# A change to a kernel

A Trainium2 kernel in Tile for eight cores. Each change is traced through the code before it is run; then its result is given, and at the end why.

## The inputs

From the reference program:

~~~python
D_MODEL = 2048
BATCH = 1
SEQ = 256
DEPTH = 2
N_MIXERS = 2
N_MOBA = (DEPTH + 1) // 2
N_RET = DEPTH // 2
MOBA_HEAD_DIM = 128
MOBA_HEADS = D_MODEL // MOBA_HEAD_DIM
MOBA_BLOCK = 256
MOBA_TOPK = 3
MOBA_Q_CHUNK = 32
ROPE_THETA = 10000.0
RET_HEADS = max(4, D_MODEL // 256)
RET_QK_DIM = D_MODEL // RET_HEADS
RET_V_DIM = 2 * D_MODEL // RET_HEADS
RET_CHUNK = 256
GN_EPS = 1e-5
FFN_DIM = 256 * ((8 * D_MODEL // 3 + 255) // 256)
CONV_WIDTH = 3
LN_EPS = 1e-5
DEEPNORM_ALPHA = (2 * DEPTH) ** 0.25
DEEPNORM_BETA = (8 * DEPTH) ** -0.25
PAD_MULT = math.lcm(MOBA_BLOCK, RET_CHUNK, MOBA_Q_CHUNK)
kernel_name = "moba_retnet_convffn_deepnorm_hybrid"
_drawn_inputs = setup_float32
def setup_float32(seed: int = 0) -> dict:
    key = jax.random.key(0)
    ks = jax.random.split(key, 14)
    D, F = D_MODEL, FFN_DIM
    nrm = lambda k, shape, scale: jax.random.normal(k, shape, jnp.float32) * scale
    return {
        "x": nrm(ks[0], (BATCH, SEQ, D), 1.0),
        "moba_wqkv": nrm(ks[1], (N_MOBA, D, 3 * D), D ** -0.5),
        "moba_wo": nrm(ks[2], (N_MOBA, D, D), D ** -0.5 * DEEPNORM_BETA),
        "ret_wq": nrm(ks[3], (N_RET, D, RET_HEADS * RET_QK_DIM), D ** -0.5),
        "ret_wk": nrm(ks[4], (N_RET, D, RET_HEADS * RET_QK_DIM), D ** -0.5),
        "ret_wv": nrm(ks[5], (N_RET, D, RET_HEADS * RET_V_DIM), D ** -0.5),
        "ret_wg": nrm(ks[6], (N_RET, D, RET_HEADS * RET_V_DIM), D ** -0.5),
        "ret_wo": nrm(ks[7], (N_RET, RET_HEADS * RET_V_DIM, D),
                      (RET_HEADS * RET_V_DIM) ** -0.5 * DEEPNORM_BETA),
        "ffn_w_in": nrm(ks[8], (DEPTH, D, 2 * F), D ** -0.5),
        "ffn_conv_w": nrm(ks[9], (DEPTH, CONV_WIDTH, 2 * F), CONV_WIDTH ** -0.5),
        "ffn_conv_b": nrm(ks[10], (DEPTH, 2 * F), 0.01),
        "ffn_w_out": nrm(ks[11], (DEPTH, F, D), F ** -0.5 * DEEPNORM_BETA),
        "ln_g": 1.0 + nrm(ks[12], (DEPTH, 2, D), 0.02),
        "ln_b": nrm(ks[13], (DEPTH, 2, D), 0.02),
    }
def setup_float32(seed=0):
    import zlib
    import numpy as np
    out = dict(_drawn_inputs(seed))
    spreads = {}
    factors = {'ffn_conv_b': 8.0}
    for name, (base, spread) in spreads.items():
        noise = np.random.default_rng([zlib.crc32(name.encode()), seed]).standard_normal(out[name].shape)
        drawn = base * np.exp(spread * noise) if base else spread * noise
        out[name] = __import__('jax').numpy.asarray(drawn.astype(out[name].dtype))
    for name, factor in factors.items():
        out[name] = (out[name] * factor).astype(out[name].dtype)
    return out
def setup_inputs():
    return {k: jnp.asarray(v).astype(jnp.bfloat16) for k, v in setup_float32(0).items()}
~~~

## The kernel

This version passes the check below.

~~~python
import ml_dtypes
import numpy as np
from concourse import mybir
import concourse.bass as bass
BF = mybir.dt.bfloat16
F32 = mybir.dt.float32
ACTF = mybir.ActivationFunctionType
ALU = mybir.AluOpType
AX = mybir.AxisListType
GROUPS = [list(range(8))]
D = 2048
FFN = 5632
FC = FFN // 8
ALPHA = 4.0 ** 0.25
NEG = -1.0e30
def input_shard_spec():
    s = ("core_a", "core_b", "hbm")
    return {
        "moba_wo": (None, s, None),
        "ret_wq": (None, None, s),
        "ret_wk": (None, None, s),
        "ret_wv": (None, None, s),
        "ret_wg": (None, None, s),
        "ret_wo": (None, s, None),
        "ffn_w_out": (None, s, None),
    }
def _tables():
    pos = np.arange(256, dtype=np.float32)
    invm = np.float32(10000.0) ** (-np.arange(0, 128, 2, dtype=np.float32) / np.float32(128))
    am = (pos[:, None] * invm[None, :]).astype(np.float32).T
    cm, sm = np.cos(am), np.sin(am)
    cos_m = np.concatenate([cm, cm], 0)
    sin_m = np.concatenate([-sm, sm], 0)
    invr = np.float32(10000.0) ** (-np.arange(0, 256, 2, dtype=np.float32) / np.float32(256))
    ar = (pos[:, None] * invr[None, :]).astype(np.float32).T
    rope = np.stack([cos_m, sin_m, np.cos(ar), np.sin(ar)], 1).astype(np.float32)
    i = np.arange(128)
    mask = np.where(i[None, :] <= i[:, None], 0.0, NEG).astype(np.float32)
    tok = (((i[:, None] % 32) // 8) == (np.arange(32)[None, :] // 8)).astype(np.float32) / 2048.0
    misc = np.concatenate([mask, tok], 1).astype(np.float32)
    ident = np.eye(128).astype(ml_dtypes.bfloat16)
    lg = np.log1p(-np.exp2(-5.0 - np.arange(8, dtype=np.float32))).astype(np.float32)
    n = np.arange(256, dtype=np.float32)
    m = np.arange(128, dtype=np.float32)
    diff = n[None, :] - m[:, None]
    dec = np.where(diff[None] >= 0, np.exp(np.maximum(diff, 0.0)[None] * lg[:, None, None]), 0.0)
    dec = (dec / 16.0).astype(np.float32).reshape(8 * 128, 256)
    return rope, misc, dec, ident
def kernel(tc, ins, outs):
    nc = tc.nc
    x = ins["x"]
    out = outs[0]
    rope_np, misc_np, dec_np, id_np = _tables()
    rope_d = nc.inline_tensor(rope_np)
    misc_d = nc.inline_tensor(misc_np)
    dec_d = nc.inline_tensor(dec_np)
    id_d = nc.inline_tensor(id_np)
    pid = nc.sync.partition_id()
    sync_dep = mybir.DependencyInfo(mybir.DependencyClass.Sync, mybir.DependencyReason.DATA)
    from contextlib import ExitStack
    es = ExitStack()
    with es:
        cst = es.enter_context(tc.sbuf_pool(name="cst", bufs=1))
        wp = es.enter_context(tc.sbuf_pool(name="wp", bufs=1))
        wk = es.enter_context(tc.sbuf_pool(name="wk", bufs=2))
        ex = es.enter_context(tc.sbuf_pool(name="ex", bufs=2))
        ps1 = es.enter_context(tc.psum_pool(name="ps1", bufs=3))
        ps3 = es.enter_context(tc.psum_pool(name="ps3", bufs=3))
        psm = es.enter_context(tc.psum_pool(name="psm", bufs=2))
        chain = []
        lim = [800 * 1024]
        def load(dst, src, small=False):
            i = nc.sync.dma_start(out=dst, in_=src)
            if small:
                return i
            size = 2
            for n in dst.shape:
                size *= n
            tot = size
            for prev, sz in reversed(chain):
                tot += sz
                if tot > lim[0]:
                    tc.add_manual_dep(i.ins, prev.ins.name, sync_dep, reason="dma throttle")
                    break
            chain.append((i, size))
            return i
        xn = [ex.tile([128, D], BF, name=f"xn{h}", tag="b4", bufs=6) for h in range(2)]
        misc = cst.tile([128, 160], F32, name="misc")
        ident = cst.tile([128, 128], BF, name="ident")
        rope = cst.tile([128, 4, 256], F32, name="rope")
        dec = cst.tile([128, 256], F32, name="dec")
        nc.scalar.dma_start(out=ident[:], in_=id_d[:])
        load(xn[0][:, 0:1024], x[0, 0:128, 0:1024])
        nc.scalar.dma_start(out=misc[:], in_=misc_d[:])
        load(xn[0][:, 1024:2048], x[0, 0:128, 1024:2048])
        def w4(name, tag="w4"):
            return wp.tile([128, 2048], BF, name=name, tag=tag, bufs=12 if tag == "w4" else 6)
        def load_rows(ap, name, rows, cols, dyn=None, tag="w4"):
            per = 2048 // cols
            tiles = []
            for k0 in range(0, rows // 128, per):
                t = w4(f"{name}{k0}", tag)
                tv = t[:].rearrange("p (k c) -> p k c", k=per)
                csl = slice(0, cols) if dyn is None else bass.ds(dyn, cols)
                if per > 1:
                    hp = per // 2 if dyn is not None else per // 4
                    for j in range(per // hp):
                        r0 = (k0 + j * hp) * 128
                        load(tv[:, j * hp:(j + 1) * hp, :], ap[r0:r0 + hp * 128, csl].rearrange("(k p) c -> p k c", p=128))
                else:
                    for j in range(4):
                        load(tv[:, 0, j * 512:(j + 1) * 512], ap[k0 * 128:(k0 + 1) * 128, j * 512:(j + 1) * 512])
                tiles.append(tv)
            def acc(k, c0, c1):
                return tiles[k // per][:, k % per, c0:c1]
            return acc
        wqkv = ins["moba_wqkv"][0]
        aq = load_rows(wqkv, "mq", D, 256, pid * 256)
        nc.scalar.dma_start(out=rope[:, 0:2, 0:128], in_=rope_d[:, 0:2, 0:128])
        load(xn[1][:, 0:1024], x[0, 128:256, 0:1024])
        load(xn[1][:, 1024:2048], x[0, 128:256, 1024:2048])
        ak = load_rows(wqkv, "mk", D, 256, pid * 256 + 2048)
        av = load_rows(wqkv, "mv", D, 256, pid * 256 + 4096)
        load(rope[:, 0:2, 128:256], rope_d[:, 0:2, 128:256], small=True)
        awo = load_rows(ins["moba_wo"][0], "mo", 256, 2048)
        hown = []
        for h in range(2):
            t = wk.tile([128, 256], BF, name=f"xo{h}", tag=f"lnhb{h}")
            load(t[:], x[0, bass.ds(pid * 16 + h * 128, 16), :].rearrange("t (c f) -> (t c) f", c=8), small=True)
            hown.append(t)
        lnt = {}
        def load_ln(i, j):
            for nm in ("g", "b"):
                t = cst.tile([128, 256], BF, name=f"ln{nm}{i}{j}", tag=f"ln{nm}", bufs=4)
                src = ins["ln_" + nm][i, j, :].rearrange("(c f) -> c f", c=8).unsqueeze(0).broadcast_to([16, 8, 256])
                load(t[:], src, small=True)
                lnt[(nm, i, j)] = t
        load_ln(0, 0)
        def load_conv(l):
            st = cst.tile([4, 2, FC], BF, name=f"cst{l}", tag="cstage")
            cw = ins["ffn_conv_w"][l].rearrange("q (g f) -> q g f", g=2)
            cb = ins["ffn_conv_b"][l].rearrange("(g f) -> g f", g=2)
            load(st[0:3, :, :], cw[:, :, bass.ds(pid * FC, FC)], small=True)
            load(st[3:4, :, :], cb[:, bass.ds(pid * FC, FC)].unsqueeze(0), small=True)
            return st
        cstage = [load_conv(0), None]
        SPL = [(0, 384), (384, 704)]
        def load_ffn(l):
            wi = ins["ffn_w_in"][l]
            tiles = {}
            for ci, (c0, c1) in enumerate(SPL):
                w = c1 - c0
                for kk in range(0, 16, 4):
                    for gi in range(2):
                        t = wp.tile([128, 4, w], BF, name=f"wi{l}_{ci}_{kk}_{gi}", tag=f"wi{ci}", bufs=8)
                        for q in range(0, 4, 2):
                            r0 = (kk + q) * 128
                            load(t[:, q:q + 2, :], wi[r0:r0 + 256, bass.ds(pid * FC + gi * FFN + c0, w)].rearrange("(k p) c -> p k c", p=128))
                        tiles[(ci, kk // 4, gi)] = t
            return tiles
        def load_wout(l):
            wo = ins["ffn_w_out"][l]
            ts = []
            for k in range(6):
                n = 128 if k < 5 else 64
                t = wp.tile([128, 2048], BF, name=f"wo{l}_{k}", tag="wo", bufs=6)
                for j in range(4):
                    load(t[0:n, j * 512:(j + 1) * 512], wo[k * 128:k * 128 + n, j * 512:(j + 1) * 512])
                ts.append(t)
            return ts
        wi0 = load_ffn(0)
        lim[0] = 900 * 1024
        wo0 = load_wout(0)
        load_ln(0, 1)
        load(rope[:, 2:4, :], rope_d[:, 2:4, :])
        load(dec[:], dec_d[bass.ds(pid * 128, 128), :], small=True)
        rq = load_rows(ins["ret_wq"][0], "rq", D, 256)
        rk = load_rows(ins["ret_wk"][0], "rk", D, 256)
        rv = load_rows(ins["ret_wv"][0], "rv", D, 512)
        rg = load_rows(ins["ret_wg"][0], "rg", D, 512)
        load_ln(1, 0)
        cstage[1] = load_conv(1)
        load_ln(1, 1)
        rwo = load_rows(ins["ret_wo"][0], "ro", 512, 2048, tag="wo")
        wi1 = load_ffn(1)
        wo1 = load_wout(1)
        mask = misc[:, 0:128]
        tokm = misc[:, 128:160]
        nhalf = cst.tile([128, 1], F32, name="nhalf")
        nc.gpsimd.memset(nhalf[:], -0.5)
        def conv_consts(l):
            p = psm.tile([128, 11, 4], BF, name="cps", tag="m")
            st = cstage[l]
            for gi in range(2):
                for i in range(5):
                    nc.tensor.transpose(p[:, gi * 5 + i, :], st[0:4, gi, i * 128:(i + 1) * 128], ident[0:4, 0:4])
                nc.tensor.transpose(p[gi * 64:gi * 64 + 64, 10, :], st[0:4, gi, 640:704], ident[0:4, 0:4])
            t = cst.tile([128, 11, 4], F32, name=f"cw{l}")
            nc.vector.tensor_copy(t[:], p[:])
            return t
        xT = [ex.tile([128, 16, 128], BF, name=f"xT{h}", tag="b4", bufs=6) for h in range(2)]
        def make_xT(h):
            for g in range(0, 16, 8):
                p = psm.tile([128, 8, 128], BF, name="xtp", tag="m")
                for k in range(8):
                    nc.tensor.transpose(p[:, k, :], xn[h][:, (g + k) * 128:(g + k + 1) * 128], ident[:])
                nc.vector.tensor_copy(xT[h][:, g:g + 4, :], p[:, 0:4, :])
                nc.scalar.copy(xT[h][:, g + 4:g + 8, :], p[:, 4:8, :])
        def reduce_scatter(part):
            m = ex.tile([128, 256], BF, name="rsm")
            with tc.collective(replica_groups=GROUPS, shared_outs=[m[:]], shared_ins=[part[:]], sems=1) as cc:
                (r,) = cc.sems
                n = cc.remote_dma_broadcast_einops(
                    m[:], part[:], remote_sem=r, reduce="R (S t) (c f) -> S (t c) f", op=ALU.add,
                    sizes={"S": 8, "t": 16, "c": 8, "f": 256})
                cc.wait_inc(r, n, acquire=[m[:]], acquire_for_writing=[part[:]])
            return m
        def all_gather(src, dst, pat, sizes=None):
            with tc.collective(replica_groups=GROUPS, shared_outs=[dst], sems=1) as cc:
                (r,) = cc.sems
                n = cc.remote_dma_broadcast_einops(dst, src, remote_sem=r, repeat=pat, sizes=sizes)
                cc.wait_inc(r, n, acquire=[dst])
        def exchange(i, j, h, mode, box):
            m = reduce_scatter(box["part", h])
            yield
            if mode == "out":
                dst = ex.tile([128, 2048], BF, name="fin", tag="b4", bufs=6)
                pat, sizes = "R (t c) f -> S (R t) (c f)", {"R": 8, "t": 16, "c": 8, "f": 256}
            else:
                dst = ex.tile([128, 8, 256], BF, name=f"hT{h}", tag="b4", bufs=6)
                pat, sizes = "R p f -> S p R f", None
            with tc.collective(replica_groups=GROUPS, shared_outs=[dst[:]], sems=1) as cc:
                (r,) = cc.sems
                s = wk.tile([128, 2], F32, name="lns")
                z = wk.tile([128, 2, 32], F32, name="lnz")
                y = wk.tile([128, 256], F32, name="lny")
                nc.vector.scalar_tensor_tensor(y[:], hown[h][:], ALPHA, m[:], op0=ALU.mult, op1=ALU.add, accum_out=s[:, 0:1])
                sq = wk.tile([128, 256], BF, name="lnsq")
                nc.scalar.activation(sq[:], y[:], ACTF.Square, accum_out=s[:, 1:2])
                nc.vector.tensor_scalar(z[:, 0, :], tokm, s[:, 0:1], None, op0=ALU.mult)
                nc.vector.tensor_scalar(z[:, 1, :], tokm, s[:, 1:2], 1e-5 / 32, op0=ALU.mult, op1=ALU.add)
                zt = wk.tile([128, 2, 32], F32, name="lnzt")
                nc.vector.transpose(zt[:].rearrange("p a b -> p (a b)"), z[:].rearrange("p a b -> p (a b)"))
                rr = wk.tile([128, 2], F32, name="lnrr")
                nc.vector.tensor_reduce(rr[:], zt[:], axis=AX.X, op=ALU.add)
                v = wk.tile([128, 1], F32, name="lnv")
                nc.vector.scalar_tensor_tensor(v[:], rr[:, 0:1], rr[:, 0:1], rr[:, 1:2], op0=ALU.mult, op1=ALU.subtract)
                nc.vector.tensor_scalar(v[:], v[:], -1.0, 1e-5, op0=ALU.mult, op1=ALU.max)
                rs = wk.tile([128, 1], F32, name="lnr")
                nc.gpsimd.tensor_tensor(rs[:], v[:], nhalf[:], op=ALU.pow)
                n1 = wk.tile([128, 256], F32, name="lnn")
                nc.vector.scalar_tensor_tensor(n1[:], y[:], rr[:, 0:1], lnt[("g", i, j)][:], op0=ALU.subtract, op1=ALU.mult)
                yield
                hb = wk.tile([128, 256], BF, name="lnhb", tag=f"lnhb{h}")
                nc.vector.scalar_tensor_tensor(hb[:], n1[:], rs[:], lnt[("b", i, j)][:], op0=ALU.mult, op1=ALU.add)
                hown[h] = hb
                if mode == "out":
                    src = hb
                else:
                    yield
                    p = psm.tile([128, 2, 16, 8], BF, name="lntp", tag="m")
                    for s2 in range(2):
                        nc.tensor.transpose(p[:, s2].rearrange("p t c -> p (t c)"), hb[:, s2 * 128:(s2 + 1) * 128], ident[:])
                    src = wk.tile([128, 256], BF, name="lnhs")
                    if mode == "k":
                        ov = src[:].rearrange("p (c s t) -> p s t c", c=8, s=2)
                    else:
                        ov = src[:].rearrange("p (t c s) -> p s t c", c=8, s=2)
                    nc.vector.tensor_copy(ov, p[:])
                n = cc.remote_dma_broadcast_einops(dst[:], src[:], remote_sem=r, repeat=pat, sizes=sizes)
                cc.wait_inc(r, n, acquire=[dst[:]])
            if mode == "out":
                nc.sync.dma_start(out=out[0, h * 128:(h + 1) * 128, :], in_=dst[:])
                return
            box["hT", h] = (hT_k if mode == "k" else hT_t)(dst)
            yield
        def hT_k(dst):
            v = dst[:].rearrange("p r (k t) -> p r k t", k=16)
            return lambda k: v[:, :, k, :]
        def hT_t(dst):
            v = dst[:].rearrange("p r (t k) -> p (r t) k", k=16)
            return lambda k: v[:, :, k]
        def out_proj(h, lhs, rhs, early, late, box):
            part = ex.tile([128, 2048], BF, name="part", tag="b4", bufs=6)
            ks = early + late
            ps = [ps3.tile([128, 512], F32, name="p3") for _ in range(2)]
            def mm(c, p, k):
                nc.tensor.matmul(p[:], lhs(k), rhs(k, c * 512, (c + 1) * 512), start=(k == ks[0]), stop=(k == ks[-1]))
            def evac(c, p):
                if c % 2 == 0:
                    nc.scalar.copy(part[:, c * 512:(c + 1) * 512], p[:])
                else:
                    nc.vector.tensor_copy(part[:, c * 512:(c + 1) * 512], p[:])
            for c in range(2):
                for k in early:
                    mm(c, ps[c], k)
            yield
            for k in late[:-1]:
                for c in range(2):
                    mm(c, ps[c], k)
            for c in range(2):
                mm(c, ps[c], ks[-1])
                evac(c, ps[c])
            for c in range(2, 4):
                p = ps3.tile([128, 512], F32, name="p3")
                for k in ks:
                    mm(c, p, k)
                evac(c, p)
                yield
            box["part", h] = part
        qkT, vt, att = {}, {}, {}
        def moba_qk(h, part, j0=0, j1=32):
            acc = (aq, ak)[part]
            if j0 == 0:
                att["pq", h, part] = ps1.tile([128, 2, 128], F32, name="pqk", tag="s1")
            pq = att["pq", h, part]
            for j in range(j0, j1):
                ti, k = divmod(j, 16)
                nc.tensor.matmul(pq[:, ti, :], acc(k, ti * 128, ti * 128 + 128), xT[h][:, k, :], start=(k == 0), stop=(k == 15))
            if j1 < 32:
                return
            tsl = slice(h * 128, h * 128 + 128)
            cosb = rope[:, 0, tsl].unsqueeze(1).broadcast_to([128, 2, 128])
            sinb = rope[:, 1, tsl].unsqueeze(1).broadcast_to([128, 2, 128])
            sw = wk.tile([128, 2, 128], F32, name="mosw", bufs=2)
            nc.scalar.copy(sw[0:64], pq[64:128])
            nc.scalar.copy(sw[64:128], pq[0:64])
            m1 = wk.tile([128, 2, 128], F32, name="mom1", bufs=2)
            nc.vector.tensor_tensor(m1[:], pq[:], cosb, op=ALU.mult)
            nc.vector.tensor_tensor(sw[:], sw[:], sinb, op=ALU.mult)
            qk = cst.tile([128, 2, 128], BF, name=f"moqk{h}{part}")
            nc.vector.tensor_tensor(qk[:], m1[:], sw[:], op=ALU.add)
            qkT[h, part] = qk
        def moba_v(h, k0, k1):
            if k0 == 0:
                att["pv", h] = ps1.tile([128, 256], F32, name="pv", tag="s1")
            pv = att["pv", h]
            for k in range(k0, k1):
                nc.tensor.matmul(pv[:], xT[h][:, k, :], av(k, 0, 256), start=(k == 0), stop=(k == 15))
            if k1 == 16:
                t = cst.tile([128, 256], BF, name=f"mov{h}")
                nc.scalar.copy(t[:], pv[:])
                vt[h] = t
        def moba_scores(h):
            nk = h + 1
            p = psm.tile([128, 2, 2, 128], F32, name="scps", tag="m")
            for hd in range(2):
                for kb in range(nk):
                    nc.tensor.matmul(p[:, hd, kb, :], qkT[h, 0][:, hd, :], qkT[kb, 1][:, hd, :], start=True, stop=True)
            sc = wk.tile([128, 2, 2, 128], F32, name="sc", bufs=2)
            mb = mask.unsqueeze(1).broadcast_to([128, 2, 128])
            if h == 1:
                nc.scalar.copy(sc[:, :, 0, :], p[:, :, 0, :])
            nc.vector.tensor_tensor(sc[:, :, h, :], p[:, :, h, :], mb, op=ALU.add)
            mx = wk.tile([128, 2], F32, name="mx")
            nc.vector.tensor_reduce(mx[:], sc[:, :, 0:nk, :], axis=AX.XY, op=ALU.max)
            sca = 128.0 ** -0.5
            nc.vector.tensor_scalar(mx[:], mx[:], -sca, None, op0=ALU.mult)
            pe = wk.tile([128, 2, 2, 128], BF, name="pexp", tag="t1k", bufs=6)
            rsum = wk.tile([128, 2], F32, name="rsum")
            for hd in range(2):
                nc.scalar.activation(pe[:, hd, 0:nk, :], sc[:, hd, 0:nk, :], ACTF.Exp, bias=mx[:, hd:hd + 1], scale=sca,
                                     accum_out=rsum[:, hd:hd + 1])
            nc.vector.reciprocal(rsum[:], rsum[:])
            for hd in range(2):
                nc.vector.tensor_scalar(pe[:, hd, 0:nk, :], pe[:, hd, 0:nk, :], rsum[:, hd:hd + 1], None, op0=ALU.mult)
            att["pe", h] = pe
        def moba_pt(h):
            nk = h + 1
            pt = psm.tile([128, 2, 2, 128], BF, name="ptp", tag="m")
            for hd in range(2):
                for kb in range(nk):
                    nc.tensor.transpose(pt[:, hd, kb, :], att["pe", h][:, hd, kb, :], ident[:])
            pts = wk.tile([128, 2, 2, 128], BF, name="pts", tag="t1k", bufs=6)
            nc.vector.tensor_copy(pts[:, :, 0:nk, :], pt[:, :, 0:nk, :])
            att["pts", h] = pts
        def moba_po(h):
            nk = h + 1
            po = psm.tile([128, 2, 128], F32, name="po", tag="m")
            for hd in range(2):
                for kb in range(nk):
                    nc.tensor.matmul(po[:, hd, :], vt[kb][:, hd * 128:(hd + 1) * 128], att["pts", h][:, hd, kb, :],
                                     start=(kb == 0), stop=(kb == nk - 1))
            oT = wk.tile([128, 2, 128], BF, name="oT")
            nc.scalar.copy(oT[:], po[:])
            att["oT", h] = oT
        def moba_out(h, box):
            oT = att["oT", h]
            for _ in out_proj(h, lambda k: oT[:, k, :], lambda k, a, b: awo(k, a, b), [0], [1], box):
                pass
        ubuf = {}
        def ffn(l, h, wi, wo, cw, box):
            hT = box["hT", h]
            if h == 0:
                ub = cst.tile([128, 11, 258], BF, name="ub", tag="ub")
                nc.gpsimd.memset(ub[:, :, 0:2], 0.0)
                ubuf[l] = ub
            ub = ubuf[l]
            t0 = 2 + h * 128
            hid = wk.tile([128, 6, 128], BF, name="hid")
            def lhs(gi, i, k):
                c0 = i * 128
                ci = 0 if c0 < 384 else 1
                c0 -= SPL[ci][0]
                n = min(128, SPL[ci][1] - SPL[ci][0] - c0)
                return wi[(ci, k // 4, gi)][:, k % 4, c0:c0 + n]
            slots = []
            for i in range(5):
                if i == 4:
                    slots.append((10, None))
                slots.append((i, 0))
                slots.append((5 + i, 1))
            c1s, c0s, gts = {}, {}, {}
            def stage1(n):
                ti, gi = slots[n]
                p = ps1.tile([128, 128], F32, name="pu", tag="s1")
                if ti < 10:
                    for k in range(16):
                        nc.tensor.matmul(p[:], lhs(gi, ti % 5, k), hT(k), start=(k == 0), stop=(k == 15))
                else:
                    for g2 in range(2):
                        for k in range(16):
                            nc.tensor.matmul(p[g2 * 64:g2 * 64 + 64, :], lhs(g2, 5, k), hT(k), start=(k == 0), stop=(k == 15))
                nc.scalar.copy(ub[:, ti, t0:t0 + 128], p[:])
                c2 = wk.tile([128, 128], F32, name="c2", bufs=3)
                nc.scalar.activation(c2[:], p[:], ACTF.Identity, bias=cw[:, ti, 3:4], scale=cw[:, ti, 2:3])
                c1 = wk.tile([128, 128], F32, name="c1", bufs=4)
                nc.vector.scalar_tensor_tensor(c1[:], ub[:, ti, t0 - 1:t0 + 127], cw[:, ti, 1:2], c2[:], op0=ALU.mult, op1=ALU.add)
                c1s[n] = c1
            def last(o, ti, c1, a, b):
                nc.vector.scalar_tensor_tensor(o, ub[a:b, ti, t0 - 2:t0 + 126], cw[a:b, ti, 0:1], c1[a:b, :], op0=ALU.mult, op1=ALU.add)
            def stage2(n):
                ti, gi = slots[n]
                if ti < 10:
                    c0 = wk.tile([128, 128], BF, name="c0", bufs=5)
                    last(c0[:], ti, c1s[n], 0, 128)
                    c0s[n] = c0
                else:
                    cg = wk.tile([64, 128], BF, name="cg", bufs=1)
                    cv = wk.tile([64, 128], BF, name="cv", bufs=1)
                    last(cg[:], 10, c1s[n], 0, 64)
                    last(cv[:], 10, c1s[n], 64, 128)
                    c0s[n] = (cg, cv)
            def gelu(n):
                ti, gi = slots[n]
                if ti < 5:
                    gt = wk.tile([128, 128], BF, name="gt", bufs=3)
                    nc.scalar.activation(gt[:], c0s[n][:], ACTF.Gelu_apprx_tanh)
                    gts[ti] = gt
                elif ti == 10:
                    gt = wk.tile([64, 128], BF, name="gt2", bufs=1)
                    nc.scalar.activation(gt[:], c0s[n][0][:], ACTF.Gelu_apprx_tanh)
                    gts[ti] = gt
            def gmul(n):
                ti, gi = slots[n]
                if gi == 1:
                    nc.vector.tensor_tensor(hid[:, ti - 5, :], c0s[n][:], gts[ti - 5][:], op=ALU.mult)
                elif gi is None:
                    nc.vector.tensor_tensor(hid[0:64, 5, :], c0s[n][1][:], gts[10][:], op=ALU.mult)
            for n in range(11):
                stage1(n)
                if n >= 1:
                    stage2(n - 1)
                if n >= 2:
                    gelu(n - 2)
                    if slots[n - 2][1] is not None:
                        gmul(n - 2)
                if n >= 3 and slots[n - 3][1] is None:
                    gmul(n - 3)
                yield
            gmul(8)
            gelu(9)
            stage2(10)
            gmul(10)
            def lo(k):
                return hid[:, k, :] if k < 5 else hid[0:64, 5, :]
            def ro(k, a, b):
                return wo[k][:, a:b] if k < 5 else wo[k][0:64, a:b]
            yield from out_proj(h, lo, ro, [0, 1, 2, 3], [5, 4], box)
        rst = {}
        def retention(h, box):
            hT = box["hT", h]
            pq = ps1.tile([128, 2, 2, 128], F32, name="prq", tag="s1")
            for ti in range(4):
                acc = (rq, rk)[ti // 2]
                o = (ti % 2) * 128
                for k in range(16):
                    nc.tensor.matmul(pq[:, ti // 2, ti % 2, :], acc(k, o, o + 128), hT(k), start=(k == 0), stop=(k == 15))
                yield
            tsl = slice(h * 128, h * 128 + 128)
            m1 = wk.tile([128, 2, 2, 128], F32, name="rom1", bufs=1)
            m2 = wk.tile([128, 2, 2, 128], F32, name="rom2", bufs=1)
            m1f = m1[:].rearrange("p a b t -> p (a b) t")
            m2f = m2[:].rearrange("p a b t -> p (a b) t")
            pqf = pq[:].rearrange("p a b t -> p (a b) t")
            nc.vector.tensor_tensor(m1f, pqf, rope[:, 2, tsl].unsqueeze(1).broadcast_to([128, 4, 128]), op=ALU.mult)
            nc.vector.tensor_tensor(m2f, pqf, rope[:, 3, tsl].unsqueeze(1).broadcast_to([128, 4, 128]), op=ALU.mult)
            qk = cst.tile([128, 2, 2, 128], BF, name=f"rqk{h}")
            nc.vector.tensor_tensor(qk[:, :, 0, :], m1[:, :, 0, :], m2[:, :, 1, :], op=ALU.subtract)
            nc.vector.tensor_tensor(qk[:, :, 1, :], m2[:, :, 0, :], m1[:, :, 1, :], op=ALU.add)
            pv = ps1.tile([128, 512], F32, name="prv", tag="s1")
            for k in range(12):
                nc.tensor.matmul(pv[:], hT(k), rv(k, 0, 512), start=(k == 0), stop=False)
                if k % 4 == 3:
                    yield
            pss = psm.tile([128, 2, 128], F32, name="rss", tag="m")
            rst[h] = [qk, None]
            for mb in range(h + 1):
                for d in range(2):
                    nc.tensor.matmul(pss[:, mb, :], rst[mb][0][:, 1, d, :], qk[:, 0, d, :], start=(d == 0), stop=(d == 1))
            sT = wk.tile([128, 2, 128], BF, name="sT")
            for mb in range(h + 1):
                o = (h - mb) * 128
                nc.vector.tensor_tensor(sT[:, mb, :], pss[:, mb, :], dec[:, o:o + 128], op=ALU.mult)
            for k in range(12, 16):
                nc.tensor.matmul(pv[:], hT(k), rv(k, 0, 512), start=False, stop=(k == 15))
            vt = cst.tile([128, 512], BF, name=f"rvt{h}")
            nc.scalar.copy(vt[:], pv[:])
            rst[h][1] = vt
            yield
            gates = {}
            def gmm(e, k0, k1):
                if k0 == 0:
                    gates["p", e] = ps1.tile([128, 128], F32, name="prg", tag="s1")
                pg = gates["p", e]
                for k in range(k0, k1):
                    nc.tensor.matmul(pg[:], hT(k), rg(k, e * 128, e * 128 + 128), start=(k == 0), stop=(k == 15))
                if k1 == 16:
                    gate = wk.tile([128, 128], BF, name="gate", bufs=4)
                    nc.scalar.activation(gate[:], pg[:], ACTF.Silu)
                    gates[e] = gate
            gmm(0, 0, 16)
            yield
            py = psm.tile([128, 512], F32, name="py", tag="m")
            for mb in range(h + 1):
                nc.tensor.matmul(py[:], sT[:, mb, :], rst[mb][1][:], start=(mb == 0), stop=(mb == h))
            st = wk.tile([128, 6], F32, name="gst")
            nc.vector.bn_stats(st[:], py[:])
            mv = wk.tile([128, 2], F32, name="gmv")
            nc.vector.bn_aggr(mv[:], st[:])
            v = wk.tile([128, 1], F32, name="gv")
            nc.vector.tensor_scalar(v[:], mv[:, 1:2], 1e-5, None, op0=ALU.add)
            rs = wk.tile([128, 1], F32, name="gr")
            nc.gpsimd.tensor_tensor(rs[:], v[:], nhalf[:], op=ALU.pow)
            yn = wk.tile([128, 512], BF, name="yn", tag="t1k", bufs=6)
            nc.vector.tensor_scalar(yn[:], py[:], mv[:, 0:1], rs[:], op0=ALU.subtract, op1=ALU.mult)
            gyT = wk.tile([128, 4, 128], BF, name="gyT", tag="t1k", bufs=6)
            gys = {}
            def gmul(e):
                gy = wk.tile([128, 128], BF, name="gy", bufs=4)
                nc.vector.tensor_tensor(gy[:], yn[:, e * 128:(e + 1) * 128], gates[e][:], op=ALU.mult)
                gys[e] = gy
            def gtr(e):
                pt = psm.tile([128, 128], BF, name="gyp", tag="m")
                nc.tensor.transpose(pt[:], gys[e][:], ident[:])
                nc.scalar.copy(gyT[:, e, :], pt[:])
            gmm(1, 0, 16)
            yield
            gmm(2, 0, 16)
            gmul(0)
            gmul(1)
            yield
            gmm(3, 0, 10)
            gtr(0)
            gtr(1)
            gmul(2)
            gmm(3, 10, 16)
            gmul(3)
            gtr(2)
            op = out_proj(h, lambda k: gyT[:, k, :], lambda k, a, b: rwo(k, a, b), [0, 1], [2, 3], box)
            next(op)
            gtr(3)
            yield
            yield from op
        box = {}
        def steps(g, n):
            for _ in range(n):
                next(g, None)
        def weave(main, side, at):
            at = list(at)
            slot = 0
            for _ in main:
                while at and at[0] <= slot:
                    next(side, None)
                    at.pop(0)
                slot += 1
            for _ in side:
                pass
        E = mybir.EngineType
        with tc.manual_schedule(engines={E.PE, E.Activation, E.DVE, E.Pool}):
            make_xT(0)
            moba_qk(0, 0)
            make_xT(1)
            moba_qk(0, 1)
            moba_qk(1, 0)
            moba_scores(0)
            moba_v(0, 0, 16)
            moba_qk(1, 1, 0, 8)
            moba_pt(0)
            moba_qk(1, 1, 8, 16)
            moba_po(0)
            moba_qk(1, 1, 16, 24)
            moba_out(0, box)
            eA = exchange(0, 0, 0, "k", box)
            next(eA)
            moba_qk(1, 1, 24, 32)
            moba_v(1, 0, 16)
            moba_scores(1)
            cw0 = conv_consts(0)
            moba_pt(1)
            moba_po(1)
            next(eA)
            next(eA)
            moba_out(1, box)
            for _ in eA:
                pass
            eB = exchange(0, 0, 1, "k", box)
            next(eB)
            F = [4, 5, 10]
            R = [5, 6, 8]
            weave(ffn(0, 0, wi0, wo0, cw0, box), eB, [2, 3, 6])
            eA = exchange(0, 1, 0, "t", box)
            next(eA)
            weave(ffn(0, 1, wi0, wo0, cw0, box), eA, F)
            eB = exchange(0, 1, 1, "t", box)
            next(eB)
            cw1 = conv_consts(1)
            weave(retention(0, box), eB, R)
            eA = exchange(1, 0, 0, "k", box)
            next(eA)
            weave(retention(1, box), eA, R)
            eB = exchange(1, 0, 1, "k", box)
            next(eB)
            weave(ffn(1, 0, wi1, wo1, cw1, box), eB, F)
            eA = exchange(1, 1, 0, "out", box)
            next(eA)
            weave(ffn(1, 1, wi1, wo1, cw1, box), eA, F)
            for _ in exchange(1, 1, 1, "out", box):
                pass
~~~

## The check

Each version is built for the chip and then run in the instruction-level simulator with its race detector on. The run must end, and the outputs must be finite and agree with the reference within bounds. A version can fail by a data race, a semaphore race, a deadlock, NaN or inf, wrong values, a read of memory that it has not written, or a refusal by the build. The simulator fills memory that was never written with NaN and refuses most reads of bytes that still belong to an earlier tile. Tile gives a tile its slot at its first write; tiles of one tag take their slots in the order in which the code first writes them, while other ready work may be reordered; a deadlock over slots is found when the kernel is built.

## Change 1, to the kernel above

~~~diff
--- before.py
+++ after.py
@@ -38,7 +38,8 @@
     mask = np.where(i[None, :] <= i[:, None], 0.0, NEG).astype(np.float32)
     tok = (((i[:, None] % 32) // 8) == (np.arange(32)[None, :] // 8)).astype(np.float32) / 2048.0
     misc = np.concatenate([mask, tok], 1).astype(np.float32)
-    ident = np.eye(128).astype(ml_dtypes.bfloat16)
+    sel = (np.arange(136)[None, :] == (i[:, None] % 16) * 8 + 7).astype(np.float32)
+    ident = np.concatenate([np.eye(128), sel], 1).astype(ml_dtypes.bfloat16)
     lg = np.log1p(-np.exp2(-5.0 - np.arange(8, dtype=np.float32))).astype(np.float32)
     n = np.arange(256, dtype=np.float32)
     m = np.arange(128, dtype=np.float32)
@@ -72,6 +73,8 @@
         def load(dst, src, small=False):
             i = nc.sync.dma_start(out=dst, in_=src)
             if small:
+                if len(chain) >= 3:
+                    tc.add_manual_dep(i.ins, chain[-3][0].ins.name, sync_dep, reason="dma order")
                 return i
             size = 2
             for n in dst.shape:
@@ -86,10 +89,11 @@
             return i
         xn = [ex.tile([128, D], BF, name=f"xn{h}", tag="b4", bufs=6) for h in range(2)]
         misc = cst.tile([128, 160], F32, name="misc")
-        ident = cst.tile([128, 128], BF, name="ident")
+        idsel = cst.tile([128, 264], BF, name="idsel")
+        ident = idsel[:, 0:128]
         rope = cst.tile([128, 4, 256], F32, name="rope")
         dec = cst.tile([128, 256], F32, name="dec")
-        nc.scalar.dma_start(out=ident[:], in_=id_d[:])
+        nc.scalar.dma_start(out=idsel[:], in_=id_d[:])
         load(xn[0][:, 0:1024], x[0, 0:128, 0:1024])
         nc.scalar.dma_start(out=misc[:], in_=misc_d[:])
         load(xn[0][:, 1024:2048], x[0, 0:128, 1024:2048])
@@ -203,7 +207,7 @@
             for g in range(0, 16, 8):
                 p = psm.tile([128, 8, 128], BF, name="xtp", tag="m")
                 for k in range(8):
-                    nc.tensor.transpose(p[:, k, :], xn[h][:, (g + k) * 128:(g + k + 1) * 128], ident[:])
+                    nc.tensor.transpose(p[:, k, :], xn[h][:, (g + k) * 128:(g + k + 1) * 128], ident)
                 nc.vector.tensor_copy(xT[h][:, g:g + 4, :], p[:, 0:4, :])
                 nc.scalar.copy(xT[h][:, g + 4:g + 8, :], p[:, 4:8, :])
         def reduce_scatter(part):
@@ -220,17 +224,17 @@
                 (r,) = cc.sems
                 n = cc.remote_dma_broadcast_einops(dst, src, remote_sem=r, repeat=pat, sizes=sizes)
                 cc.wait_inc(r, n, acquire=[dst])
-        def exchange(i, j, h, mode, box):
-            m = reduce_scatter(box["part", h])
-            yield
+        def ln_gather(i, j, h, mode, box, m):
             if mode == "out":
-                dst = ex.tile([128, 2048], BF, name="fin", tag="b4", bufs=6)
-                pat, sizes = "R (t c) f -> S (R t) (c f)", {"R": 8, "t": 16, "c": 8, "f": 256}
+                nd = h + 1
+                pt = 128 // nd
+                dst = [ex.tile([pt, 2048], BF, name="fin", tag="b4", bufs=6) for _ in range(nd)]
+                pat, sizes = "R (t c) f -> S (R t) (c f)", {"R": 8, "t": 16 // nd, "c": 8, "f": 256}
             else:
-                dst = ex.tile([128, 8, 256], BF, name=f"hT{h}", tag="b4", bufs=6)
+                nd = 1
+                dst = [ex.tile([128, 8, 256], BF, name=f"hT{h}", tag="b4", bufs=6)]
                 pat, sizes = "R p f -> S p R f", None
-            with tc.collective(replica_groups=GROUPS, shared_outs=[dst[:]], sems=1) as cc:
-                (r,) = cc.sems
+            with tc.collective(replica_groups=GROUPS, shared_outs=[d[:] for d in dst], sems=nd) as cc:
                 s = wk.tile([128, 2], F32, name="lns")
                 z = wk.tile([128, 2, 32], F32, name="lnz")
                 y = wk.tile([128, 256], F32, name="lny")
@@ -238,11 +242,13 @@
                 sq = wk.tile([128, 256], BF, name="lnsq")
                 nc.scalar.activation(sq[:], y[:], ACTF.Square, accum_out=s[:, 1:2])
                 nc.vector.tensor_scalar(z[:, 0, :], tokm, s[:, 0:1], None, op0=ALU.mult)
+                yield
                 nc.vector.tensor_scalar(z[:, 1, :], tokm, s[:, 1:2], 1e-5 / 32, op0=ALU.mult, op1=ALU.add)
                 zt = wk.tile([128, 2, 32], F32, name="lnzt")
                 nc.vector.transpose(zt[:].rearrange("p a b -> p (a b)"), z[:].rearrange("p a b -> p (a b)"))
                 rr = wk.tile([128, 2], F32, name="lnrr")
                 nc.vector.tensor_reduce(rr[:], zt[:], axis=AX.X, op=ALU.add)
+                yield
                 v = wk.tile([128, 1], F32, name="lnv")
                 nc.vector.scalar_tensor_tensor(v[:], rr[:, 0:1], rr[:, 0:1], rr[:, 1:2], op0=ALU.mult, op1=ALU.subtract)
                 nc.vector.tensor_scalar(v[:], v[:], -1.0, 1e-5, op0=ALU.mult, op1=ALU.max)
@@ -260,20 +266,49 @@
                     yield
                     p = psm.tile([128, 2, 16, 8], BF, name="lntp", tag="m")
                     for s2 in range(2):
-                        nc.tensor.transpose(p[:, s2].rearrange("p t c -> p (t c)"), hb[:, s2 * 128:(s2 + 1) * 128], ident[:])
+                        nc.tensor.transpose(p[:, s2].rearrange("p t c -> p (t c)"), hb[:, s2 * 128:(s2 + 1) * 128], ident)
                     src = wk.tile([128, 256], BF, name="lnhs")
                     if mode == "k":
                         ov = src[:].rearrange("p (c s t) -> p s t c", c=8, s=2)
                     else:
                         ov = src[:].rearrange("p (t c s) -> p s t c", c=8, s=2)
                     nc.vector.tensor_copy(ov, p[:])
-                n = cc.remote_dma_broadcast_einops(dst[:], src[:], remote_sem=r, repeat=pat, sizes=sizes)
-                cc.wait_inc(r, n, acquire=[dst[:]])
+                np_ = 128 // nd
+                ns = [cc.remote_dma_broadcast_einops(d[:], src[q * np_:(q + 1) * np_, :], remote_sem=r, repeat=pat, sizes=sizes)
+                      for q, (d, r) in enumerate(zip(dst, cc.sems))]
+                for d, r, n in zip(dst, cc.sems, ns):
+                    cc.wait_inc(r, n, acquire=[d[:]])
             if mode == "out":
-                nc.sync.dma_start(out=out[0, h * 128:(h + 1) * 128, :], in_=dst[:])
+                ov = out[0, h * 128:(h + 1) * 128, :].rearrange("(R q t) f -> q R t f", R=8, q=nd)
+                for q, d in enumerate(dst):
+                    nc.sync.dma_start(out=ov[q], in_=d[:])
                 return
-            box["hT", h] = (hT_k if mode == "k" else hT_t)(dst)
-            yield
+            box["hT", h] = (hT_k if mode == "k" else hT_t)(dst[0])
+            yield
+        def exchange(i, j, h, mode, box):
+            m = reduce_scatter(box["part", h])
+            yield
+            yield from ln_gather(i, j, h, mode, box, m)
+        def exchange_fast(i, j, h, mode, box):
+            rv = [ex.tile([128, 1024], BF, name="rv", tag="rv", bufs=2) for _ in range(2)]
+            with tc.collective(replica_groups=GROUPS, shared_outs=[t[:] for t in rv], sems=2) as cc:
+                yield
+                part = box["part", h]
+                ns = []
+                for q in range(2):
+                    ns.append(cc.remote_dma_broadcast_einops(
+                        rv[q][:], part[:, q * 1024:(q + 1) * 1024], remote_sem=cc.sems[q],
+                        rearrange="R (S t) f -> S (R t) f", sizes={"R": 8, "S": 8, "t": 16}))
+                    if q == 0:
+                        yield
+                for q in range(2):
+                    cc.wait_inc(cc.sems[q], ns[q], acquire=[rv[q][:]])
+            yield
+            ps = psm.tile([128, 256], F32, name="rsum", tag="m")
+            for c in range(8):
+                nc.tensor.matmul(ps[:], idsel[:, 135 - c:263 - c], rv[c // 4][:, (c % 4) * 256:(c % 4) * 256 + 256],
+                                 start=(c == 0), stop=(c == 7))
+            yield from ln_gather(i, j, h, mode, box, ps)
         def hT_k(dst):
             v = dst[:].rearrange("p r (k t) -> p r k t", k=16)
             return lambda k: v[:, :, k, :]
@@ -282,6 +317,7 @@
             return lambda k: v[:, :, k]
         def out_proj(h, lhs, rhs, early, late, box):
             part = ex.tile([128, 2048], BF, name="part", tag="b4", bufs=6)
+            box["part", h] = part
             ks = early + late
             ps = [ps3.tile([128, 512], F32, name="p3") for _ in range(2)]
             def mm(c, p, k):
@@ -301,13 +337,17 @@
             for c in range(2):
                 mm(c, ps[c], ks[-1])
                 evac(c, ps[c])
+            yield
             for c in range(2, 4):
                 p = ps3.tile([128, 512], F32, name="p3")
                 for k in ks:
                     mm(c, p, k)
-                evac(c, p)
+                if c == 2:
+                    evac(c, p)
+                else:
+                    nc.scalar.copy(part[:, 1536:1792], p[:, 0:256])
+                    nc.vector.tensor_copy(part[:, 1792:2048], p[:, 256:512])
                 yield
-            box["part", h] = part
         qkT, vt, att = {}, {}, {}
         def moba_qk(h, part, j0=0, j1=32):
             acc = (aq, ak)[part]
@@ -370,7 +410,7 @@
             pt = psm.tile([128, 2, 2, 128], BF, name="ptp", tag="m")
             for hd in range(2):
                 for kb in range(nk):
-                    nc.tensor.transpose(pt[:, hd, kb, :], att["pe", h][:, hd, kb, :], ident[:])
+                    nc.tensor.transpose(pt[:, hd, kb, :], att["pe", h][:, hd, kb, :], ident)
             pts = wk.tile([128, 2, 2, 128], BF, name="pts", tag="t1k", bufs=6)
             nc.vector.tensor_copy(pts[:, :, 0:nk, :], pt[:, :, 0:nk, :])
             att["pts", h] = pts
@@ -386,9 +426,8 @@
             att["oT", h] = oT
         def moba_out(h, box):
             oT = att["oT", h]
-            for _ in out_proj(h, lambda k: oT[:, k, :], lambda k, a, b: awo(k, a, b), [0], [1], box):
-                pass
-        ubuf = {}
+            return out_proj(h, lambda k: oT[:, k, :], lambda k, a, b: awo(k, a, b), [0], [1], box)
+        ubuf, mixw = {}, {}
         def ffn(l, h, wi, wo, cw, box):
             hT = box["hT", h]
             if h == 0:
@@ -411,6 +450,12 @@
                 slots.append((i, 0))
                 slots.append((5 + i, 1))
             c1s, c0s, gts = {}, {}, {}
+            if h == 0:
+                mixw[l] = wp.tile([128, 16, 128], BF, name=f"mx{l}", tag="mx", bufs=1)
+            mx = mixw[l]
+            def mix(kk):
+                for gi in range(2):
+                    nc.gpsimd.tensor_copy(mx[:, kk * 4:kk * 4 + 4, gi * 64:gi * 64 + 64], wi[(1, kk, gi)][:, :, 256:320])
             def stage1(n):
                 ti, gi = slots[n]
                 p = ps1.tile([128, 128], F32, name="pu", tag="s1")
@@ -418,9 +463,8 @@
                     for k in range(16):
                         nc.tensor.matmul(p[:], lhs(gi, ti % 5, k), hT(k), start=(k == 0), stop=(k == 15))
                 else:
-                    for g2 in range(2):
-                        for k in range(16):
-                            nc.tensor.matmul(p[g2 * 64:g2 * 64 + 64, :], lhs(g2, 5, k), hT(k), start=(k == 0), stop=(k == 15))
+                    for k in range(16):
+                        nc.tensor.matmul(p[:], mx[:, k, :], hT(k), start=(k == 0), stop=(k == 15))
                 nc.scalar.copy(ub[:, ti, t0:t0 + 128], p[:])
                 c2 = wk.tile([128, 128], F32, name="c2", bufs=3)
                 nc.scalar.activation(c2[:], p[:], ACTF.Identity, bias=cw[:, ti, 3:4], scale=cw[:, ti, 2:3])
@@ -467,6 +511,8 @@
                         gmul(n - 2)
                 if n >= 3 and slots[n - 3][1] is None:
                     gmul(n - 3)
+                if h == 0 and 2 <= n < 6:
+                    mix(n - 2)
                 yield
             gmul(8)
             gelu(9)
@@ -552,7 +598,7 @@
                 gys[e] = gy
             def gtr(e):
                 pt = psm.tile([128, 128], BF, name="gyp", tag="m")
-                nc.tensor.transpose(pt[:], gys[e][:], ident[:])
+                nc.tensor.transpose(pt[:], gys[e][:], ident)
                 nc.scalar.copy(gyT[:, e, :], pt[:])
             gmm(1, 0, 16)
             yield
@@ -595,45 +641,51 @@
             moba_qk(1, 0)
             moba_scores(0)
             moba_v(0, 0, 16)
-            moba_qk(1, 1, 0, 8)
+            moba_qk(1, 1, 0, 24)
             moba_pt(0)
-            moba_qk(1, 1, 8, 16)
+            xA = exchange_fast(0, 0, 0, "k", box)
+            next(xA)
+            moba_qk(1, 1, 24, 28)
             moba_po(0)
-            moba_qk(1, 1, 16, 24)
-            moba_out(0, box)
-            eA = exchange(0, 0, 0, "k", box)
-            next(eA)
-            moba_qk(1, 1, 24, 32)
+            moba_qk(1, 1, 28, 32)
+            op = moba_out(0, box)
+            steps(op, 2)
+            next(xA)
+            steps(op, 3)
+            next(xA)
             moba_v(1, 0, 16)
             moba_scores(1)
             cw0 = conv_consts(0)
+            steps(xA, 3)
             moba_pt(1)
+            next(xA)
             moba_po(1)
-            next(eA)
-            next(eA)
-            moba_out(1, box)
-            for _ in eA:
-                pass
+            op = moba_out(1, box)
+            next(op)
+            next(xA)
+            steps(op, 9)
+            next(xA, None)
             eB = exchange(0, 0, 1, "k", box)
             next(eB)
-            F = [4, 5, 10]
-            R = [5, 6, 8]
-            weave(ffn(0, 0, wi0, wo0, cw0, box), eB, [2, 3, 6])
+            F = [5, 6, 7, 8, 11]
+            weave(ffn(0, 0, wi0, wo0, cw0, box), eB, [4, 5, 6, 7, 10])
             eA = exchange(0, 1, 0, "t", box)
             next(eA)
             weave(ffn(0, 1, wi0, wo0, cw0, box), eA, F)
             eB = exchange(0, 1, 1, "t", box)
             next(eB)
             cw1 = conv_consts(1)
-            weave(retention(0, box), eB, R)
+            weave(retention(0, box), eB, F)
             eA = exchange(1, 0, 0, "k", box)
             next(eA)
-            weave(retention(1, box), eA, R)
+            weave(retention(1, box), eA, F)
             eB = exchange(1, 0, 1, "k", box)
             next(eB)
             weave(ffn(1, 0, wi1, wo1, cw1, box), eB, F)
             eA = exchange(1, 1, 0, "out", box)
             next(eA)
-            weave(ffn(1, 1, wi1, wo1, cw1, box), eA, F)
-            for _ in exchange(1, 1, 1, "out", box):
-                pass
+            xB = exchange_fast(1, 1, 1, "out", box)
+            def both():
+                yield from eA
+                yield from xB
+            weave(ffn(1, 1, wi1, wo1, cw1, box), both(), [5, 6, 7, 8, 12, 14])
~~~

### Trace

1. The hunks in order:
   - `_tables`: `ident` becomes [128, 264], an identity plus a 136-column selector.
   - `load`: small loads gain a dependency on `chain[-3]`.
   - `idsel` tile; `ident` is now a slice of it.
   - `exchange` is split into `exchange` and `ln_gather`, with two new yields. In "out" mode it has `nd = h + 1` destinations and semaphores.
   - `exchange_fast`: two `rv` tiles (new tag, 2 slots), two semaphores, a PSUM `rsum` on tag "m", eight matmuls.
   - `out_proj`: `box["part", h]` is set at the start, one more yield, last evacuation split over two engines.
   - `moba_out` returns a generator.
   - `ffn`: `mx` tile (1 slot) filled by Pool; slot 8 uses one 16-matmul chain.
   - Main sequence and weave lists are changed.

2. Selector values. `sel[p, j]` is 1 where j = (p%16)*8+7. `idsel[:, 135 - c:263 - c]` starts at selector column 7-c, so output column q holds 1 where q = (p%16)*8+c. c=0 reads 135..262, c=3 reads 132..259, c=7 reads 128..255; the tile ends at 264. Output partition t*8+c sums the eight rows p = R*16+t over columns of chunk c. `rv[c // 4][:, (c % 4) * 256...]` is chunk c, since each `rv` holds 1024 columns. The layout "S (R t) f" puts sender R's token t at R*16+t. The output partition t*8+c equals the old "S (t c) f" layout.

3. Is the PSUM accumulation legal? The output is 256 fp32 = 1 KiB, in one bank, with `start=(c == 0)` and `stop=(c == 7)`. The Trainium skill's PSUM page says the first matmul clears the bits of the bank over the quadrants it writes, and the rest add. The tile owns its bank, so no second group is open there. The DVE reader `scalar_tensor_tensor(y, hown, ALPHA, m[:])` has one PSUM input, which is the permitted number.

4. `exchange_fast` as xA. First next: collective entered. `steps(op, 2)`: the first trip sets `box["part", 0]` and runs the early matmuls; the second evacuates c=0,1, which is columns 0..1023. Second next sends q=0, those columns. `steps(op, 3)` evacuates c=2, then c=3, and ends. Third next sends q=1, waits on both semaphores with their own counts, and leaves the collective. Each wait has its own semaphore and acquires its own `rv`, so increments of one half cannot meet the other's wait.

5. Is `part` protected without `shared_ins`? The old reduction listed it; the new form is a `rearrange` send. The unchanged `all_gather` form likewise sends an unlisted local source. The internals of the collective call are left out, so nothing is concluded against it. Part columns are read only after both evacuations in code order, which Tile tracks.

6. xA's rest. `steps(xA, 3)`: matmuls and the z row; `rr`; then `rs` and `n1`. Next: `hb`, yield. Next after `next(op)`: transposes, gather, wait, `box["hT", 0]`. `next(xA, None)` ends it. `ffn(0, 0)` starts later, so its key exists. Could PE wait for ever on `rv`? All sends of every core depend on PE work placed before the `rsum` matmuls, so every core reaches its sends first.

7. xB inside `both()`. eA has taken one next. At slots 5, 6, 7 it takes its three yields; at slot 8 it finishes and xB enters its collective. ffn yields slots 0..10; `out_proj` yields 11 (early), 12 (c=0,1), 13 (c=2), 14 (c=3). xB's send q=0 falls at 12 and q=1 at 14. `box["part", 1]` was replaced before slot 11's yield, so it names the new tile. The tail loop drains the reduction and output.

8. Other weaves. `exchange` in "k"/"t" mode needs five nexts after the first: z, rr, n1, hb, gather. [4,5,6,7,10] and [5,6,7,8,11] have five each. Retention's slot 11 is the yield after `gtr(3)`; it has later `out_proj` yields, and the lists fit. The "m" tag's tiles `pss` and `py` are consumed by DVE within their own step, so neither stays open across `lntp`.

9. b4 slots. First writes run xn0, xn1, xT0, xT1, part0, hT0, then part1 needs xn0's slot, whose readers (`make_xT`) are done. At the end part, fin, part and two more fins follow tiles whose last readers precede. `rv` for xB reuses xA's slots after the eight matmuls.

10. `mx`. `mix(0..3)` runs at n=2..5, filling k 0..15, columns gi*64..+64 from `[:, :, 256:320]` of a 320-wide tile; old `lhs(g2, 5, k)` gave the same columns 256..319. The read comes at n=8, the `(10, None)` slot. Pool copies SBUF to SBUF, which is legal. For l=1 the single slot is rewritten after `ffn(0, 1)`'s reads. In the weave, Pool's `rs` power comes after the copies.

11. "Out" split. For h=1, `src[q * 64...]` holds tokens q*8..q*8+7; destination row is R*8+t; `"(R q t) f"` places it at R*16+q*8+t. Correct. Is `ov[q]` [8, 8, 2048] against [64, 2048] a refusal? `load_ln` already copies [16, 8, 256] into [128, 256], with equal element counts in the same order.

12. `chain[-3]` dependencies point only to earlier loads. `cstage[1]` now waits on `rg` loads, whose slots free after `moba_out(1)`; `conv_consts(1)` comes later. No cycle.

13. The split evacuation has ScalarE and VectorE read one bank; Tile serializes two engines on one bank.

14. SBUF bytes per partition, 32-byte padded. Old: cst 26,208; wp 118,784; ex 25,600; wk 41,856; total 212,448. Growth: `idsel` 288, `rv` 4,096, `mx` 4,096; new total 220,928. Active SBUF is 229,376. The SBUF page's roughly 208 KiB (212,992) subtracts 16 KiB for the software descriptor ring; this total exceeds that by 7,936. The printed DMAs go through sync and scalar, but how remote DMAs are issued and whether the build keeps the carveout are not printed. This is the main risk, left unproved.

15. Weighing: values, order, slots and semaphores close. The riskiest new access is the `rsum` matmul on `rv`, closed by `cc.wait_inc(cc.sems[q], ns[q], acquire=[rv[q][:]])`. The forecast is a pass, with a space refusal as the chief alternative.

Verdict before the run: it passes the check (chance of passing: 64 in 100).

### Result

The version was refused by the build.

~~~text
ValueError: Not enough space for pool "ex" with 29 kb per partition, max_allocated=0 in MemoryType.SB. There was 21.09375 kb per partition left
Pool allocated at kernel.py:75
~~~

## Trying a fix

Step 14 found this fault. Pool "ex" needs 29 KiB, or 29,696 bytes; 21.09375 KiB, or 21,600, remain, so 8,096 are missing. `rv`, `mx` and `idsel` added 8,480. Sharing slots between `wk` tiles that never live together supplies the room and keeps every addition.

~~~diff
--- before.py
+++ after.py
@@ -238,5 +238,5 @@
                 s = wk.tile([128, 2], F32, name="lns")
                 z = wk.tile([128, 2, 32], F32, name="lnz")
-                y = wk.tile([128, 256], F32, name="lny")
+                y = wk.tile([128, 256], F32, name="lny", tag="f1a")
                 nc.vector.scalar_tensor_tensor(y[:], hown[h][:], ALPHA, m[:], op0=ALU.mult, op1=ALU.add, accum_out=s[:, 0:1])
                 sq = wk.tile([128, 256], BF, name="lnsq")
@@ -255,5 +255,5 @@
                 rs = wk.tile([128, 1], F32, name="lnr")
                 nc.gpsimd.tensor_tensor(rs[:], v[:], nhalf[:], op=ALU.pow)
-                n1 = wk.tile([128, 256], F32, name="lnn")
+                n1 = wk.tile([128, 256], F32, name="lnn", tag="f1b")
                 nc.vector.scalar_tensor_tensor(n1[:], y[:], rr[:, 0:1], lnt[("g", i, j)][:], op0=ALU.subtract, op1=ALU.mult)
                 yield
@@ -363,8 +363,8 @@
             cosb = rope[:, 0, tsl].unsqueeze(1).broadcast_to([128, 2, 128])
             sinb = rope[:, 1, tsl].unsqueeze(1).broadcast_to([128, 2, 128])
-            sw = wk.tile([128, 2, 128], F32, name="mosw", bufs=2)
+            sw = wk.tile([128, 2, 128], F32, name="mosw", tag="f1a", bufs=2)
             nc.scalar.copy(sw[0:64], pq[64:128])
             nc.scalar.copy(sw[64:128], pq[0:64])
-            m1 = wk.tile([128, 2, 128], F32, name="mom1", bufs=2)
+            m1 = wk.tile([128, 2, 128], F32, name="mom1", tag="f1b", bufs=2)
             nc.vector.tensor_tensor(m1[:], pq[:], cosb, op=ALU.mult)
             nc.vector.tensor_tensor(sw[:], sw[:], sinb, op=ALU.mult)
@@ -388,5 +388,5 @@
                 for kb in range(nk):
                     nc.tensor.matmul(p[:, hd, kb, :], qkT[h, 0][:, hd, :], qkT[kb, 1][:, hd, :], start=True, stop=True)
-            sc = wk.tile([128, 2, 2, 128], F32, name="sc", bufs=2)
+            sc = wk.tile([128, 2, 2, 128], F32, name="sc", tag="f2", bufs=2)
             mb = mask.unsqueeze(1).broadcast_to([128, 2, 128])
             if h == 1:
@@ -422,5 +422,5 @@
                     nc.tensor.matmul(po[:, hd, :], vt[kb][:, hd * 128:(hd + 1) * 128], att["pts", h][:, hd, kb, :],
                                      start=(kb == 0), stop=(kb == nk - 1))
-            oT = wk.tile([128, 2, 128], BF, name="oT")
+            oT = wk.tile([128, 2, 128], BF, name="oT", tag="oS")
             nc.scalar.copy(oT[:], po[:])
             att["oT", h] = oT
@@ -535,6 +535,6 @@
                 yield
             tsl = slice(h * 128, h * 128 + 128)
-            m1 = wk.tile([128, 2, 2, 128], F32, name="rom1", bufs=1)
-            m2 = wk.tile([128, 2, 2, 128], F32, name="rom2", bufs=1)
+            m1 = wk.tile([128, 2, 2, 128], F32, name="rom1", tag="f2", bufs=2)
+            m2 = wk.tile([128, 2, 2, 128], F32, name="rom2", tag="f2", bufs=2)
             m1f = m1[:].rearrange("p a b t -> p (a b) t")
             m2f = m2[:].rearrange("p a b t -> p (a b) t")
@@ -555,5 +555,5 @@
                 for d in range(2):
                     nc.tensor.matmul(pss[:, mb, :], rst[mb][0][:, 1, d, :], qk[:, 0, d, :], start=(d == 0), stop=(d == 1))
-            sT = wk.tile([128, 2, 128], BF, name="sT")
+            sT = wk.tile([128, 2, 128], BF, name="sT", tag="oS")
             for mb in range(h + 1):
                 o = (h - mb) * 128
~~~

The tags `f1a` and `f1b` save 2,048 bytes each, `f2` 4,096 and `oS` 1,024: 9,216 against 8,096, so 1,120 remain. The moba tiles are read out before the first `lny` or `rom1` write, and each shared tag keeps two equal slots, so no slot wait should close a cycle. The remaining risk is a fault in the new exchanges that the refusal hid, in the pushed `part` or the two `fin` tiles. Chance of passing: 77 in 100.

The patched version passed the check.

The pass confirms that the lower total fits and that the shared slots and new exchanges pass the check. The 1,120 spare bytes are arithmetic, which a pass does not measure. "`wk` tiles that never live together" is false of `rom1` and `rom2`: both are live in one retention, in the two slots of `f2`. The patch cures the fault and gives up no printed part; the patched version was not run on a chip.

## Why change 1 failed

The rule is that all SBUF pools open at the same time share one budget per partition, and a tag costs its slots times its largest padded tile. The Trainium skill's SBUF page gives about 208 KiB on trn2 after the descriptor scratch, and the refusal bears that out to within 160 bytes, which the printed lines do not explain. Before the change the total of 212,448 bytes lay under that figure, so the earlier version fitted only by the 544 bytes left under it, or 384 under the limit that the refusal implies.

On a chip. The build refuses this version, so no program exists and nothing reaches a chip.

The trace in hindsight. Step 14 went wrong in its conclusion, not its sum. It had an excess over the page's figure, then left it unproved because "whether the build keeps the carveout" was not printed, and weighed the total against 229,376 active bytes. The SBUF page already subtracts 16 KiB for trn2, and the step's own old total left only 544 bytes below that limit, so two new tags of 4,096 bytes each could not fit. Step 15 then ranked this overrun below a pass.

Step 4's statement that xA "waits on both semaphores" is loose. `cc.wait_inc` holds no engine by default; this core's later reads and writes of the acquired `rv` tiles, here first the `rsum` matmuls, wait for the counts. That does not alter the step's conclusion. The patched version showed no second fault.

To carry over. When a change adds SBUF tiles or slots, total every pool in padded bytes, set that against about 208 KiB per partition on trn2, and let an excess decide the forecast. A previous total within a few hundred bytes of that figure means any new 4 KiB tag must be paid for elsewhere, for example by a removed slot, a smaller tile or a shared tag.
